# A change to a kernel

A Trainium2 kernel in raw Bass. Each change is traced through the code before it is run; then its result is given, and at the end why.

## The inputs

From the reference program:

~~~python
D_MODEL = 1024
BATCH = 1
SEQ = 256
DEPTH = 1
N_META = 16
RET_HEADS = 8
RET_QK_DIM = 128
RET_V_DIM = 128
RET_CHUNK = 128
ROPE_BASE = 10000.0
LRU_WIDTH = D_MODEL
LRU_BLOCKS = 4
LRU_BLOCK = LRU_WIDTH // LRU_BLOCKS
CONV_WIDTH = 4
LRU_C = 8.0
FFN_HIDDEN = ((8 * D_MODEL // 3 + 255) // 256) * 256
RET_QK = RET_HEADS * RET_QK_DIM
RET_V = RET_HEADS * RET_V_DIM
IN_COLS = 2 * RET_QK + 2 * RET_V + 2 * LRU_WIDTH + 2 * D_MODEL
NORM_EPS = 1e-6
CHUNK = 64
D_MIX = D_MODEL
D_MLSTM = D_MIX // 2
N_MLSTM_HEADS = 4
DH_MLSTM = D_MLSTM // N_MLSTM_HEADS
CONV_W = 4
D_GMLP = D_MIX - D_MLSTM
N_GMLP_GROUPS = 8
DG_GMLP = D_GMLP // N_GMLP_GROUPS
GMLP_BLOCK = 128
D_IN = 4 * D_MLSTM + 2 * N_MLSTM_HEADS + 2 * D_GMLP
N_EXPERT_GROUPS = 4
EXPERTS_PER_GROUP = 8
N_EXPERTS = N_EXPERT_GROUPS * EXPERTS_PER_GROUP
TOP_K = 2
D_FF_EXPERT = 512
MOE_BLOCK = 128
EPS = 1e-6
_drawn_inputs = setup_inputs
def setup_inputs(seed=0):
    out = dict(first_inputs(seed))
    for name, value in second_inputs(seed + 1).items():
        if name != "x":
            out[name + "_2"] = value
    return out
def setup_inputs(seed=0):
    import zlib
    import numpy as np
    out = dict(_drawn_inputs(seed))
    spreads = {}
    factors = {'lru_ba': 64.0,
     'lru_bx': 44.841,
     'b_igate_2': 64.0,
     'g_mlstm_out_2': 12.014,
     'g_gmlp_v_2': 49.28,
     'b_spatial_2': 64.0,
     'g_gmlp_out_2': 11.611,
     'b_router_group_2': 48.812,
     'b_router_expert_2': 24.703,
     'final_g_2': 8.382,
     'ffn_norm_w': 2.741,
     'norm2_g_2': 7.123}
    for name, (base, spread) in spreads.items():
        noise = np.random.default_rng([zlib.crc32(name.encode()), seed]).standard_normal(out[name].shape)
        drawn = base * np.exp(spread * noise) if base else spread * noise
        out[name] = __import__('jax').numpy.asarray(drawn.astype(out[name].dtype))
    for name, factor in factors.items():
        out[name] = (out[name] * factor).astype(out[name].dtype)
    return out
~~~

## The kernel

This version passes the check below. Parts that the changes do not touch are left out, as marked.

~~~python
from contextlib import ExitStack
import numpy as np
import concourse.bass as bass
from concourse import mybir
F32 = mybir.dt.float32
F32R = mybir.dt.float32r
ALU = mybir.AluOpType
ACT = mybir.ActivationFunctionType
AX = mybir.AxisListType
P = 128
D = 1024
KT = D // P
T = 256
NM = 16
# ... lines 15 to 21 left out
NS = 3
CAP = 64
NFIX = 4
PAIRS = (20, 16)
RSZ = 2200
NREG = 10
# ... lines 28 to 30 left out
ROWS2 = [("b_spatial_2", 8), ("g_mlstm_out_2", 4), ("g_gmlp_out_2", 4), ("final_norm_w", 8)]
def tables():
# ... lines 33 to 55 left out
    own = (np.arange(NE) < NFIX).astype(f)
    pl[:, 256:288] = own
    pl[:, 288:320] = own * CAP * np.arange(NE)
    pl[:, 320:352] = CAP * NFIX - CAP * own
# ... lines 60 to 62 left out
    above[:NFIX, 0] = BIG
    pl[:, 896:1024] = above.reshape(1, 128)
    blocks = np.tile(np.arange(40, dtype=f) - NFIX, (1, 1))
# ... lines 66 to 69 left out
class Tally:
    def __init__(self, sem):
        self.sem, self.n = sem, 0
# ... lines 73 to 121 left out
def build(nc, io, out):
    with ExitStack() as ctx:
        def sb(name, shape, dt=F32):
            return ctx.enter_context(nc.sbuf_tensor(name, shape, dt))
        def sem(name):
            return ctx.enter_context(nc.semaphore(name))
        ring = sb("ring", [P, NS, 4096])
        R = sb("R", [P, NREG, RSZ])
        xm = R[0:NM, 3, 0:1024]
        RB = sb("RB", [P, TT])
        par = sb("par", [P, 168])
        ident = sb("ident", [P, P])
        desc = R[:, 0, 2048:2112]
        wif = R[:, 0, 2112:2176].rearrange("p (k n) -> p k n", k=KT)
        wr = sb("wr", [P, KT, 36])
        rb = sb("rb", [P, 36])
        bif = sb("bif", [4, 2])
        sml = R[:, 5, 2048:2176]
        psum = [ctx.enter_context(nc.psum_tensor(f"pb{i}", [P, 512], F32)) for i in range(8)]
        with ExitStack() as cut:
            def sbr(name, shape):
                return cut.enter_context(nc.sbuf_tensor(name, shape, F32R))
            wh, wl = sbr("wh", [P, NW, 1024]), sbr("wl", [P, NW, 1024])
            ah, al = sbr("ah", [P, KT, TT]), sbr("al", [P, KT, TT])
            bh, bl = sbr("bh", [P, KT, T]), sbr("bl", [P, KT, T])
# ... lines 147 to 153 stand in the diff
        c1 = sb("c1", [P, 16])
        eid = sb("eid", [1, 40], mybir.dt.int32)
        live = sb("live", [1, 40], mybir.dt.int32)
        flag = sb("flag", [P, 1], mybir.dt.int32)
        def reg(i, cols=None, n=None):
            v = R[:, i, :]
            return v[:, 0:cols].rearrange("p (a b) -> p a b", a=n) if n else v
        def flat(v):
            return v.rearrange("p a b -> p (a b)")
        X = reg(0, 2048, 2)
        XC = X.rearrange("p t (h c) -> p t h c", h=2)
        prow = [R[:, 9, 0:128], R[:, 9, 128:256], R[:, 9, 256:384]]
        w_lru = R[:, 6:8, :].rearrange("p a b -> p (a b)")[:, 0:4096].rearrange("p (a g k n) -> p a g k n", a=2, g=4, k=2)
        XS = reg(2, 2048, 2)
        xsm = R[0:NM, 5, 0:1024]
        square = flat(st[:, 2:4, :])
        lruT = R[:, 4, 0:8 * 275].rearrange("p (a b) -> p a b", a=8)
        rotC, rotS = st[:, 0, 0:TT], st[:, 1, 0:TT]
        vm = st[0:NM, 2:4, :].rearrange("p a b -> p (a b)")
        cT, rT, iT = reg(3, 8 * TT, 8), reg(8, 8 * TT, 8), reg(9, 8 * TT, 8)
        aT, tT = reg(4, 8 * TT, 8), reg(2, 8 * TT, 8)
        dec = reg(7)[:, 0:H1 * TT].rearrange("p (a b) -> p a b", a=H1)
        kT, qT, V = reg(1, 8 * TT, 8), reg(6, 2048, 8), reg(5, 2048, 2)
        O, GR, GA, GB = reg(4, 2048, 2), reg(8, 2048, 2), reg(5, 2048, 2), reg(2, 2048, 2)
        LG = reg(3, 2048, 8)
        ssq = sml[:, 48:64].rearrange("p (t h) -> p t h", t=2)
        zf = iT[:, :, NM:TT]
# ... lines 181 to 187 stand in the diff
        VE = R[:, 6, 0:2 * 4 * 132].rearrange("p (t h d) -> p t h d", t=2, h=4)
        SO, UG = reg(7, 1024, 2), R[:, 7, 1024:2048].rearrange("p (a b) -> p a b", a=2)
        VG = reg(1, 1024, 2)
        gif = sml[:, 112:128].rearrange("p (t c) -> p t c", t=2)
        acol = sml[:, 64:80].rearrange("p (t x h) -> p t x h", t=2, x=2)
        WS = R[:, 3, 0:1024].rearrange("p (g t) -> p g t", g=8)
        Y = reg(2, 2048, 2)
        yss, vss, gss = sml[:, 80:88], sml[:, 88:90], sml[:, 90:106]
        tab, c40 = R[:, 6, 1024:2048], R[0:1, 6, 2048:2088]
        xT = R[:, 3, 0:2048].rearrange("p (k t) -> p k t", k=8)
        XH = flat(al)[:, 0:2048].rearrange("p (a k q) -> p a k q", a=2, k=KT)
        XL = flat(bh).rearrange("p (a k q) -> p a k q", a=2, k=KT)
        X8 = X.rearrange("p a (q k) -> p a k q", k=KT)
        U, ONE, OWN, OWN64, START, ONE32, IOTA, ABOVE = (tab[:, a:b] for a, b in (
            (0, 128), (128, 256), (256, 288), (288, 320), (320, 352), (352, 384), (384, 896), (896, 1024)))
        def rows(j):
            v = R[0:4, 9, 1024:2048] if j < 4 else R[0:4, 6, 1056:2080]
            return v.rearrange("p (j t) -> p j t", j=4)[:, j % 4, :]
        def gates2(i):
            return tmpb[:, i - 1, :]
# ... lines 208 to 210 left out
        for page, names in enumerate((ROWS0, ROWS1, ROWS2)):
            PAGE.append(sum(n for _, _, _, n in cuts))
            at = 0
            for name, n in names:
                col[name] = PAGE[page] + at
                cuts.append((name, page, at, n))
                at += n
        assert PAGE == [0, 8, P]
        n_page2 = at
        first_cut, cuts = cuts[0], cuts[1:]
        def pc(name, i=0):
            return par[:, col[name] + i:col[name] + i + 1]
        col["both_norms"] = P + n_page2
        g2rows = par[:, P + n_page2 + KT:P + n_page2 + 2 * KT]
        def par_rows(name):
            axes = ("a", "a b", "a b c")[len(io[name].shape) - 1]
# ... lines 227 to 234 stand in the diff
        s_sq, s_nv, s_np, s_xs, s_nt, s_nh, s_nl = (sem(n) for n in (
            "squares", "mean", "rstd", "x_scaled", "x_turned", "x_hi", "x_lo"))
        s_hi, s_lo, s_mm = sem("w_hi"), sem("w_lo"), sem("w_products")
        s_ea, s_ev = sem("out_by_act"), sem("out_by_dve")
        s_conv, s_gm, s_gate = (sem(n) for n in ("conv", "gate_products", "gates"))
        s_rbc, s_rbt, s_rb = (sem(n) for n in ("scales_wide", "scales_turned", "scales_rows"))
        s_sa, s_sc, s_sqr = sem("scan_act"), sem("scan_dve"), sem("scan_sqrt")
        s_qk = sem("qkT")
        s_hs, s_hd, s_ho, s_hc = (sem(n) for n in ("head_scores", "head_decayed", "head_out", "head_copied"))
        s_zg, s_zm, s_zh, s_zl = (sem(n) for n in ("z_gelu", "z_product", "z_hi", "z_lo"))
        s_on, s_op, s_og = sem("o_mean"), sem("o_rstd"), sem("o_gated")
        s_gt, s_gh, s_gl = sem("go_turned"), sem("go_hi"), sem("go_lo")
        s_m, s_mt, s_mh, s_ml = sem("mixed"), sem("mixed_turned"), sem("mixed_hi"), sem("mixed_lo")
        s_ft, s_fh, s_fl, s_h2 = (sem(n) for n in ("hidden_turned", "hidden_hi", "hidden_lo", "residual"))
        s_f1, s_f1a, s_f1p = sem("final_dve"), sem("final_squares"), sem("final_rstd")
        s_dn, s_xh, s_xl = sem("down_half"), sem("x_normed_hi"), sem("x_normed_lo")
        s_w8h, s_w8l, s_gif, s_gia = sem("if_hi"), sem("if_lo"), sem("if_products"), sem("if_copied")
        s_qt, s_qc, s_cq, s_cs = sem("qk_turned"), sem("qk_copied"), sem("qk_conv"), sem("qk_silu")
        s_ra, s_rd, s_rc, s_rr = sem("rows_act"), sem("rows_dve"), sem("rows_turned"), sem("rows_columns")
        s_wt, s_ws = sem("ws_turned"), sem("ws_masked")
        s_ms, s_md, s_me, s_mo, s_my = (sem(n) for n in ("m_scores", "m_weights", "m_exp", "m_out", "m_scaled"))
        s_vs, s_vn, s_vp, s_sp, s_gy = (sem(n) for n in ("vg_squares", "vg_dve", "vg_rstd", "spatial", "gated"))
        s_y, s_yp, s_yt, s_yh, s_yl = (sem(n) for n in ("y_dve", "y_rstd", "y_turned", "y_hi", "y_lo"))
        s_one = sem("ones")
        s_lg, s_rt_d, s_rt_a, s_rk = sem("logits"), sem("route_dve"), sem("route_act"), sem("ranks")
        s_sel, s_gx, s_xga, s_xgd = sem("selected"), sem("gathered"), sem("gather_act"), sem("gather_dve")
        s_ch, s_sg, s_hp, s_htp, s_ht = (sem(n) for n in ("chunk_used", "silu", "hidden", "hid_turned", "hidT"))
        s_ypa, s_ypd, s_cb, s_sw, s_swp, s_swt = (sem(n) for n in (
            "down_act", "down_dve", "combined", "sel_weights", "sel_turned", "swT"))
        s_pg, s_rx, s_rw, s_cf = (sem(n) for n in ("weight_positions", "route_exp_in", "route_weights", "route_flag"))
        s_eid, s_ln, s_lp, s_la = sem("block_experts"), sem("last_dve"), sem("last_rstd"), sem("last_squares")
# ... lines 266 to 295 left out
            for i, b, x in zip(tiles, banks or tiles, by):
                if x in "AD":
                    n_out[x] += 1
                    OUT[name, i] = ((s_ea if x == "A" else s_ev), n_out[x])
                if banks:
                    PRIOR[name, i] = OUT.get(user.get(b))
                    user[b] = (name, i)
        def pieces_of(name):
            return PIECES[NAMES.index(name)]
# ... lines 305 to 318 stand in the diff
        def halves(p, NQ):
            return p in (0, NQ - 1)
        def chunk_view(m):
            return slot_view(chunk_slot(m)).rearrange("p j (k n) -> p j k n", k=4 if m % 6 < 4 else 2)
        def chunk_row(m, kk):
            v = slot_view(chunk_slot(m))
            if m % 6 < 4:
                return v[:, kk // 4, kk % 4 * 512:kk % 4 * 512 + 512]
            return v[:, kk // 2, kk % 2 * 1024:kk % 2 * 1024 + 1024]
        def chunk_here(m, NQ):
            s = chunk_slot(m)
            dense = len([i for i in range(1, N0) if i % NS == s]) if s < NS else 0
            loads = sum(2 if halves(x // 6, NQ) else 1 for x in range(m + 1) if chunk_slot(x) == s)
            return s_ring[s], 16 * dense + 16 * loads
        def chunk_source(m):
            p, x = divmod(m, 6)
            if x < 4:
                return io[("w_gate_2", "w_up_2")[x % 2]][0], p, 8, 4 * (x // 2), 4
            return io["w_down_2"][0], p, 4, 2 * (x - 4), 2
        def whole_source(m):
            x = m % 6
            return io[("w_gate_2", "w_up_2", "w_down_2")[x // 2]][0], x % 2
# ... lines 341 to 350 stand in the diff
        def ring_piece(c):
            i, k, kn, _ = pieces[c]
            if NAMES[i] in COLUMNS:
                return ring_view(i)[:, :, k * P:(k + 1) * P]
            return ring_view(i)[:, k:k + kn, :]
        def cut_view(t, c):
            _, _, kn, n = pieces[c]
            return t[:, c % NW, 0:kn * n].rearrange("p (k n) -> p k n", k=kn)
        def sync(e):
# ... lines 360 to 368 left out
            for name, page, at, n in cuts[1::2]:
                e.dma_start(prow[page][at:at + n, :], par_rows(name)).then_inc(s_par, 16)
            for i, (w, k0, kn, c0, n) in enumerate(chunks):
                if i == 0:
                    continue
                if i >= NS:
                    e.wait_ge(s_lo, PIECES[i - NS][-1] + 1)
                src = w[k0 * P:(k0 + kn) * P, c0:c0 + n].rearrange("(k p) n -> p k n", p=P)
                e.dma_start(ring_view(i), src).then_inc(s_ring[i % NS], 16)
            def fixed(m, NQ):
                if not halves(m // 6, NQ):
                    w, j = whole_source(m)
                    e.dma_start(whole_run(m), whole_rows(w[m // 6 * 2 + j], m, 8 if m % 6 < 4 else 4)).then_inc(
                        s_ring[chunk_slot(m)], 16)
                    return
                w, p, per, k0, kn = chunk_source(m)
                for j in range(2):
                    v = w[2 * p + j].rearrange("(p k) n -> p k n", k=per)[:, k0:k0 + kn, :]
                    e.dma_start(chunk_view(m)[:, j], v).then_inc(s_ring[chunk_slot(m)], 16)
            e.wait_ge(s_lo, PIECES[N0 - 3][-1] + 1)
            fixed(0, PAIRS[0])
            e.wait_ge(s_y, N_YN)
            fixed(1, PAIRS[0])
            fixed(2, PAIRS[0])
            e.wait_ge(s_lo, PIECES[N0 - 2][-1] + 1)
            fixed(3, PAIRS[0])
            e.wait_ge(s_lo, PIECES[N0 - 1][-1] + 1)
            fixed(4, PAIRS[0])
# ... lines 397 to 413 stand in the diff
                    if halves(p, NQ):
                        for j in range(2):
                            v = w[bass.ds(which[j], 1)].rearrange("a (p k) n -> p (a k) n", k=per)[:, k0:k0 + kn, :]
                            e.dma_start(chunk_view(m)[:, j], v, cond=used[j] == 1, cond_hint=True).then_inc(
                                s_ring[chunk_slot(m)], 16)
                        continue
                    w, j = whole_source(m)
# ... lines 421 to 426 stand in the diff
                e.wait_ge(s_out, 32)
            e.wait_ge(s_cf, 2)
            over = e.value_load(flag[0:1, 0:1], min_val=0, max_val=1)
            with e.If(over == 1):
                experts(PAIRS[0])
            with e.Else():
                experts(PAIRS[1])
        def gpsimd(e):
            def power(v, m=P):
# ... lines 436 to 445 left out
            for dst, src in (
# ... lines 447 to 450 left out
                    (rb[:, 0:4], io["b_router_group_2"].partition_broadcast(P)[:, 0, :]),
                    (rb[:, 4:36], io["b_router_expert_2"].partition_broadcast(P)[:, 0, :]),
                    (bif[:, 0:1], io["b_igate_2"].rearrange("a h -> h a")),
                    (bif[:, 1:2], io["b_fgate_2"].rearrange("a h -> h a")),
                    (g2rows, io["norm2_g_2"].rearrange("a (p k) -> p (a k)", k=KT))):
                e.dma_start(dst, src).then_inc(s_c, 16)
            e.wait_ge(s_gm, 16)
            e.dma_start(reg(7)[:, 0:H1 * TT], io["dec"]).then_inc(s_dec, 16)
            e.wait_ge(s_on, 1)
            power(sml[:, 48:64]).then_inc(s_op, 1)
            e.wait_ge(s_nv, 4)
            power(sml[:, 1:3]).then_inc(s_np, 1)
# ... lines 463 to 470 stand in the diff
            e.wait_ge(s_f1, 6)
            power(sml[:, 1:3]).then_inc(s_f1p, 1)
            e.wait_ge(s_vn, 1)
            power(vss).then_inc(s_vp, 1)
            e.wait_ge(s_y, 3)
            power(gss).then_inc(s_yp, 1)
            e.wait_ge(s_y, 9)
            power(yss).then_inc(s_yp, 1)
            e.wait_ge(s_y, N_YN)
            e.dma_start(tab, io["place"]).then_inc(s_c3, 16)
            e.dma_start(c40, io["blocks"]).then_inc(s_c3, 16)
# ... lines 482 to 493 left out
        def tensor(e):
# ... lines 495 to 519 left out
            def columns(name, q, x):
                c, b = pieces_of(name)[q], PROJ[NAMES.index(name)][2][q]
                a, at = (0, 0) if name[0] == "k" or name[:3] == "lru" else (NM, 256 * (q % 2) if name[0] == "q" else 0)
                h, l = cut_view(wh, c), cut_view(wl, c)
                o = psum[b][:, at:at + TT - a]
# ... lines 525 to 536 left out
            def norm_turn():
                for k in range(KT):
# ... lines 539 to 544 left out
                    at = 0
                    for i in range(3):
                        m = SPAN[i][1]
                        src = (xm if i == 0 else X[:, i - 1, :])[:, k * P:(k + 1) * P]
                        t = turn(psum[3 + k % 5][:, at:at + m], src, m)
                        at += m
# ... lines 551 to 584 left out
            def values(h):
# ... lines 586 to 592 left out
                e.matmul(psum[b][:, 0:P], tmpb[:, s, 0:128], V[:, 0, hv], start=False, stop=True)
                e.matmul(psum[b][:, P:2 * P], st[0:NM, s, P:2 * P], vm[:, hv], start=True, stop=False)
                e.matmul(psum[b][:, P:2 * P], tmpb[:, s, 128:256], V[:, 0, hv], start=False, stop=False)
                e.matmul(psum[b][:, P:2 * P], tmpb[:, s, 256:384], V[:, 1, hv], start=False, stop=True).then_inc(s_ho, 1)
            e.wait_ge(s_nl, 8)
            for q in range(4):
# ... lines 599 to 603 left out
                if q == 2:
                    e.wait_ge(s_rbc, 3)
                    for i in range(3):
                        a, m = SPAN[i]
                        t = turn(psum[6][:, a:a + m], tmpb[0:m, 0, i * P:(i + 1) * P], m)
# ... lines 609 to 685 left out
            def x_turn(name, j0, banks):
                for i in (1, 2):
                    e.wait_ge(*OUT[name, i])
                turn4(banks[0], X, j0).then_inc(s_nt, 2)
                turn4(banks[1], X, j0 + 2).then_inc(s_nt, 2)
# ... lines 691 to 748 left out
            turn4(2, X, 0).then_inc(s_nt, 2)
            turn4(6, X, 2).then_inc(s_nt, 2)
            e.wait_ge(s_h2, 4)
            turn4(5, X, 4).then_inc(s_nt, 2)
            turn4(7, X, 6).then_inc(s_nt, 2)
# ... lines 754 to 768 left out
                if g == 3:
                    e.wait_ge(s_qc, 1)
                turn4((5, 6, 7, 5)[g], QK, 2 * g).then_inc(s_qt, 1)
            def gate_rows():
                e.wait_ge(s_gia, 1)
                for x in range(2):
                    for i in range(2):
                        t = turn(psum[2][0:4, x * 256 + i * P:x * 256 + (i + 1) * P], gif[:, i, 4 * x:4 * x + 4], P)
                t.then_inc(s_rc, 1)
# ... lines 778 to 784 stand in the diff
                t.then_inc(s_rc, 1)
            def ws_turn(half):
                e.wait_ge(s_spa, 16)
                if half == 0:
                    e.wait_ge(s_qc, 4)
                b = 6 + half
                for g in range(4):
                    t = turn(psum[b][:, g * P:(g + 1) * P], wsp[:, 4 * half + g, :], P)
                t.then_inc(s_wt, 1)
# ... lines 794 to 803 left out
            def m_values(h):
                s, b = h % 2, 6 + h % 2
                w = tmpb[:, s, :]
# ... lines 807 to 885 left out
            t.then_inc(s_lg, 1)
            CH = st[:, 0, :].rearrange("p (a i n) -> p a i n", a=8, i=2)[:, 6]
            e.wait_ge(s_rt_d, N_CH)
            e.wait_ge(s_c3, 32)
            e.matmul(psum[1][:, 32:96].rearrange("p (a n) -> p a n", a=2), ONE,
                     CH[:, 0:1, :].broadcast_to([P, 2, 32]), start=True, stop=False)
# ... lines 892 to 894 left out
            def experts(NQ):
                SEL, SELT, WCOL, XG, YH, YL, SW, HP, HT = expert_tiles()
                NG = NQ // 2
# ... lines 898 to 915 left out
                def weights_turn(g):
                    e.wait_ge(s_sw, 4 * g + 4)
                    e.wait_ge(s_hp, 2 * g + 1)
                    for c in range(2):
                        for i in range(2):
                            t = turn(psum[1][:, (2 * c + i) * P:(2 * c + i + 1) * P], SW[:, i, c * P:(c + 1) * P], P)
                    t.then_inc(s_swp, 1)
                def products(m, b):
# ... lines 924 to 926 left out
                    e.wait_ge(*chunk_here(m, NQ))
# ... lines 928 to 933 left out
                    t.then_inc(s_ch, 1)
                def whole(p, x, b):
                    g, off = p // 2, (p % 2) * P
                    for j in range(2):
                        e.wait_ge(*chunk_here(6 * p + 2 * x + j, NQ))
# ... lines 939 to 943 left out
                    t.then_inc(s_ch, 2)
                def whole_down(p, more):
                    e.wait_ge(s_ht, p + 1)
                    for j in range(2):
                        e.wait_ge(*chunk_here(6 * p + 4 + j, NQ))
                    for n in range(2):
# ... lines 950 to 953 left out
                        for kk in range(4):
                            for j in range(2):
                                t = e.matmul(psum[3 - n][64 * j:64 * j + 64, :], HT[:, kk, 64 * j:64 * j + 64],
                                             chunk_row(6 * p + 4 + j, kk)[:, 512 * n:512 * n + 512], start=kk == 0,
                                             stop=kk == 3)
                    t.then_inc(s_ch, 2)
                def hidden_turn(p):
                    e.wait_ge(s_hp, p + 1)
# ... lines 962 to 965 left out
                    for k in range(4):
                        t = turn(psum[3][:, k * P:(k + 1) * P], HP[:, k::4], P)
# ... lines 968 to 976 left out
                def last_down(p):
                    e.wait_ge(s_ht, p + 1)
                    e.wait_ge(s_ypd, 2 * p)
                    for n in range(2):
                        for c in range(2):
                            w = chunk_view(6 * p + 4 + c)
                            if n == 0:
                                e.wait_ge(*chunk_here(6 * p + 4 + c, NQ))
                            for k in range(2):
                                kk = 2 * c + k
                                for j in range(2):
                                    t = e.matmul(psum[3 - n][64 * j:64 * j + 64, :], HT[:, kk, 64 * j:64 * j + 64],
                                                 w[:, j, k, 512 * n:512 * n + 512], start=kk == 0, stop=kk == 3)
                        t.then_inc(s_ch, 1)
# ... lines 991 to 997 left out
                def down(p, more):
                    e.wait_ge(s_ht, p + 1)
                    for c in range(2):
                        m = 6 * p + 4 + c
                        w = chunk_view(m)
                        e.wait_ge(*chunk_here(m, NQ))
                        for n in range(2):
# ... lines 1005 to 1009 left out
                            for k in range(2):
                                kk = 2 * c + k
                                for j in range(2):
                                    t = e.matmul(psum[3 - n][64 * j:64 * j + 64, :], HT[:, kk, 64 * j:64 * j + 64],
                                                 w[:, j, k, 512 * n:512 * n + 512], start=kk == 0, stop=kk == 3)
                        t.then_inc(s_ch, 1)
                e.wait_ge(s_rt_d, N_POS)
                e.wait_ge(s_xl, 2)
                for p in range(NQ):
                    g = p // 2 + 1
                    more = g < NG
                    if p:
                        e.wait_ge(s_hp, p)
                    if not halves(p, NQ):
# ... lines 1024 to 1027 left out
                    for h in range(2) if halves(p, NQ) else ():
# ... lines 1029 to 1047 left out
                        down(p, more)
                    elif p < NQ - 1:
                        whole_down(p, more)
                    else:
                        last_down(p)
            e.wait_ge(s_cf, 2)
            over = e.value_load(flag[0:1, 0:1], min_val=0, max_val=1)
            with e.If(over == 1):
                experts(PAIRS[0])
# ... lines 1057 to 1066 stand in the diff
            def total(src, dst, m=P, w=D):
                return e.activation(square[0:m, 0:w], src, ACT.Square, accum_out=dst)
            state = [0]
            def hi():
                c = state[0]
                if c == len(pieces):
                    return
                state[0] += 1
                i, k, kn, n = pieces[c]
# ... lines 1076 to 1095 left out
            for name, page, at, n in cuts[0::2]:
                e.dma_start(prow[page][at:at + n, :], par_rows(name)).then_inc(s_par, 16)
# ... lines 1098 to 1105 left out
            for i in range(3):
# ... lines 1107 to 1112 left out
                total(xm if i == 0 else X[:, i - 1, :], sml[0:m, i:i + 1], m).then_inc(s_sq, 1)
# ... lines 1114 to 1192 left out
            gate_out("gr0", GR, 0, ACT.Silu, True)
# ... lines 1194 to 1197 left out
            gate_out("gr1", GR, 1, ACT.Silu, True)
# ... lines 1199 to 1254 left out
            for i in (1, 2):
                e.wait_ge(*OUT["wo1", i])
                e.wait_ge(s_sq, 2 + i)
                total(X[:, i - 1, :], sml[:, i:i + 1]).then_inc(s_sq, 1)
# ... lines 1259 to 1264 left out
            for j in range(7):
                n = 512 if j < 5 else 256
                if j < 6:
# ... lines 1268 to 1276 left out
                    for i in (1, 2):
# ... lines 1278 to 1280 left out
                        e.activation(gates2(i)[:, 0:n], psum[i - 1][:, 0:n], ACT.Silu, scale=sml[:, i:i + 1]).then_inc(s_ea, 1)
# ... lines 1282 to 1291 left out
            for i in range(2):
# ... lines 1293 to 1296 left out
                total(X[:, i, :], sml[:, 108 + i:109 + i]).then_inc(s_f1a, 1)
# ... lines 1298 to 1333 left out
            e.activation(flat(cqT), flat(cqT), ACT.Silu).then_inc(s_cs, 1)
# ... lines 1335 to 1339 left out
            def m_exp(h):
                e.wait_ge(s_md, 2 * h + 1)
                e.activation(tmpb[:, h % 2, 0:384], tmpb[:, h % 2, 0:384], ACT.Exp).then_inc(s_me, 1)
# ... lines 1343 to 1371 left out
            for i in (1, 2):
                e.wait_ge(*OUT["o21", i])
                e.wait_ge(*((s_sq, 6) if i == 2 else (s_vs, 2)))
                total(X[:, i - 1, :], sml[:, i:i + 1]).then_inc(s_sq, 1)
# ... lines 1376 to 1378 left out
            M = st[:, 0, :].rearrange("p (a i n) -> p a i n", a=8, i=2)
# ... lines 1380 to 1383 left out
            def experts(NQ):
                SEL, SELT, WCOL, XG, YH, YL, SW, HP, HT = expert_tiles()
                NG = NQ // 2
                def gather_out(g, kk):
                    e.wait_ge(s_gx, 4 * g + kk + 1)
                    if g >= 2:
                        e.wait_ge(s_ch, 12 * g - 14)
                    for k in (2 * kk, 2 * kk + 1):
                        t = e.activation(XG[g % 2][:, k, :], psum[2][:, (k % 2) * 256:(k % 2 + 1) * 256], Copy,
                                         scale=g2rows[:, k:k + 1])
                    t.then_inc(s_xga, 1)
                for p in range(NQ):
                    g = p // 2 + 1
                    more = g < NG
                    if p == 0:
                        gather_out(0, 0)
                        gather_out(0, 2)
# ... lines 1401 to 1407 stand in the diff
                    if p:
                        e.wait_ge(s_cb, 2 * p)
                    for n in range(2):
                        e.wait_ge(s_ch, 6 * p + 5 + n if p == NQ - 1 else 6 * p + 6)
                        e.activation(YH[:, n * 512:(n + 1) * 512], psum[3 - n][:, :], Copy,
                                     scale=WCOL[:, p % 2:p % 2 + 1]).then_inc(s_ypa, 1)
                for i in range(2):
                    e.wait_ge(s_ln, 3 + i)
                    if i:
                        e.wait_ge(s_la, 1)
                    total(X[:, i, :], sml[:, 110 + i:111 + i]).then_inc(s_la, 1)
            e.wait_ge(s_cf, 2)
            over = e.value_load(flag[0:1, 0:1], min_val=0, max_val=1)
            with e.If(over == 1):
                experts(PAIRS[0])
            with e.Else():
                experts(PAIRS[1])
        def vector(e):
# ... lines 1426 to 1465 left out
            def parameters():
# ... lines 1467 to 1469 left out
                e.tensor_tensor(par[:, P + n_page2:P + n_page2 + 8], par[:, col["final_norm_w"]:col["final_norm_w"] + 8],
# ... lines 1471 to 1485 left out
            def scales_wide():
                e.wait_ge(s_np, 3)
                for i in range(3):
                    m = SPAN[i][1]
                    e.tensor_copy(tmpb[0:m, 0, i * P:(i + 1) * P], sml[0:m, i:i + 1].broadcast_to([m, P])).then_inc(s_rbc, 1)
# ... lines 1491 to 1527 left out
            def rotate(name, q):
                h = 4 * int(name[1]) + q
                b = PROJ[NAMES.index(name)][2][q]
                if name[0] == "q":
                    n, o = 2, qT[:, h - 1:h + 1, :]
                    x, w = (v.rearrange("p (h t) -> p h t", h=2) for v in (psum[b][:, :], tmpb[:, h // 2 % 2, :]))
                    c, s = (v[:, NM:TT].unsqueeze(1).broadcast_to([P, 2, T]) for v in (rotC, rotS))
                else:
                    o, x, w, c, s = kT[:, h, :], psum[b][:, 0:TT], tmpb[:, h % 2, 0:TT], rotC, rotS
# ... lines 1537 to 1545 left out
            def decay(h):
# ... lines 1547 to 1553 left out
                e.tensor_tensor(tmpb[:, s, 0:256], psum[2][:, 256:512], dec[:, h, 0:256], mult)
                e.wait_ge(s_hs, 2 * h + 2)
                e.tensor_tensor(tmpb[:, s, 256:384], psum[5][:, 0:128], dec[:, h, 0:128], mult).then_inc(s_hd, 1)
# ... lines 1557 to 1645 left out
            def o_norm(i):
# ... lines 1647 to 1653 left out
                e.tensor_tensor(o3, o3, ssq[:, i, :].unsqueeze(2).broadcast_to([P, 8, P]), mult).then_inc(s_og, 1)
# ... lines 1655 to 1700 left out
            def residual(name, c):
                for i in (1, 2):
                    v = X[:, i - 1, c * 512:(c + 1) * 512]
# ... lines 1704 to 1726 left out
            def hidden_lo(j):
                nk = (512 if j < 5 else 256) // P
                for i in (1, 2):
                    at = (slice(None), slice(4 * (j % 2), 4 * (j % 2) + nk), slice((i - 1) * P, i * P))
                    e.wait_ge(s_fh, 2 * j + i)
                    e.tensor_tensor(al[at], psum[1 + i][:, 0:nk * P].rearrange("p (a c) -> p a c", a=nk), ah[at],
# ... lines 1733 to 1760 left out
            for c in range(2):
                e.wait_ge(*((s_mm, ACC["dn5"]) if c else (s_dn, 1)))
                for i in range(2):
                    v = X[:, i, c * 512:(c + 1) * 512]
                    e.tensor_tensor(v, v, psum[4 + 2 * i + c][:, :], add).then_inc(s_h2, 1)
            x_lo(2, 0, 2, "both_norms")
            x_lo(2, 2, 6, "both_norms")
            lo()
            x_lo(2, 4, 5, "both_norms")
            lo()
            x_lo(2, 6, 7, "both_norms")
            e.wait_ge(s_w8h, 1)
            e.tensor_tensor(wl8[:, :, :], wif, wh8[:, :, :], sub).then_inc(s_w8l, 1)
# ... lines 1774 to 1780 stand in the diff
                    e.wait_ge(s_f1a, 2)
                    mean(s1, D).then_inc(s_f1, 1)
                if q == 2:
                    e.wait_ge(s_f1p, 1)
                    e.wait_ge(s_f1a, 4)
                    e.tensor_tensor(ss, ss, s1, mult).then_inc(s_f1, 1)
                    e.wait_ge(s_f1, 4)
                    e.tensor_tensor(ss, ss, s1, mult).then_inc(s_f1, 1)
                    e.wait_ge(s_f1, 5)
                    mean(ss, D).then_inc(s_f1, 1)
                    for i in range(2):
                        e.tensor_scalar(X[:, i, :], XS[:, i, :], s1[:, i:i + 1], None, mult).then_inc(s_f1, 1)
# ... lines 1793 to 1842 left out
            def ws_mask(half):
                e.wait_ge(s_wt, half + 1)
                e.tensor_tensor(WS[:, 4 * half:4 * half + 4, :], psum[6 + half][:, :].rearrange("p (g t) -> p g t", g=4),
                                tri.rearrange("p (a t) -> p a t", a=1).broadcast_to([P, 4, P]), mult).then_inc(s_ws, 1)
# ... lines 1847 to 1863 left out
            for i in range(2):
                e.scalar_tensor_tensor(VG[:, i, :], VG[:, i, :], vss[:, i:i + 1], gv, mult, mult).then_inc(s_vn, 1)
            def m_weights(h):
                s = h % 2
                w = tmpb[:, s, :]
# ... lines 1869 to 1901 left out
            def squares(half, sums, n, at):
                v = Y[:, :, 512 * half:512 * half + 512]
                e.tensor_tensor(sq, v, v, mult).then_inc(s_y, 1)
                e.wait_ge(s_y, at + 1)
                e.tensor_reduce(sums, sq.rearrange("p a (g c) -> p (a g) c", g=512 // n), AX.X, add).then_inc(s_y, 1)
                e.wait_ge(s_y, at + 2)
                mean(sums, n).then_inc(s_y, 1)
            def normed(half, sums, n):
                g_ = 512 // n
                for i in range(2):
                    v = Y[:, i, 512 * half:512 * half + 512].rearrange("p (g c) -> p g c", g=g_)
                    e.tensor_tensor(v, v, sums[:, g_ * i:g_ * i + g_].unsqueeze(2).broadcast_to([P, g_, n]),
# ... lines 1914 to 1967 left out
            M = st[:, 0, :].rearrange("p (a i n) -> p a i n", a=8, i=2)
# ... lines 1969 to 1974 left out
            def wide(c, n):
                return c1[:, c:c + 2].unsqueeze(2).broadcast_to([P, 2, n])
            e.wait_ge(s_c, 144)
            e.wait_ge(s_lg, 1)
# ... lines 1979 to 1983 left out
            dg4 = desc[:, 32:36].rearrange("p (a n) -> p a n", a=1).broadcast_to([P, 2, 4])
            d32 = desc[:, 0:32].rearrange("p (a n) -> p a n", a=1).broadcast_to([P, 2, 32])
            e.memset(st[:, 1, 256:257], 0.0)
            step(e.tensor_reduce(both(0), Lg, AX.X, ALU.max))
# ... lines 1988 to 1990 left out
            step(e.tensor_reduce(both(2), G, AX.X, ALU.max))
# ... lines 1992 to 1996 left out
            e.tensor_tensor(x4(A)[:, 0], x4(Le)[:, 0], B4[:, 0, :].unsqueeze(2).broadcast_to([P, 4, 8]), add)
            step(e.tensor_tensor(x4(A)[:, 1], x4(Le)[:, 1], B4[:, 1, :].unsqueeze(2).broadcast_to([P, 4, 8]), add))
            def first_max(oh, c):
                step(e.tensor_reduce(both(c), A, AX.X, ALU.max))
                step(e.tensor_tensor(oh, A, wide(c, 32), ALU.is_equal))
                step(e.tensor_tensor(oh, oh, d32, mult))
                step(e.tensor_reduce(both(c + 2), oh, AX.X, ALU.max))
# ... lines 2004 to 2010 left out
            CE, CI, BH, DD = M[:, 0, 0, :], M[:, 0, 1, :], M[:, 1, 0, :], M[:, 1, 1, :]
# ... lines 2012 to 2014 left out
            def row(v):
                return v.rearrange("p (a n) -> p a n", a=1).broadcast_to([P, 2, 32])
# ... lines 2017 to 2020 left out
            step(e.tensor_tensor(CMP, tot.unsqueeze(2).broadcast_to([P, 32, 4]), ABOVE.rearrange("p (e c) -> p e c", e=32),
                                 ALU.is_gt))
            step(e.tensor_reduce(CE, CMP, AX.X, add))
            step(e.tensor_tensor_scan(EX[:, 1:32], ONE32[:, 0:31], CE[:, 0:31], 0.0, mult, add))
            e.tensor_tensor_scan(CI, ONE32, CE, 0.0, mult, add).then_inc(s_cf, 1)
            step(e.scalar_tensor_tensor(BH, EX, float(CAP), START, mult, add))
            e.wait_ge(s_cf, 1)
            e.tensor_scalar(flag[:, :], CI[:, 31:32], float(2 * PAIRS[1] - NFIX), None, ALU.is_gt).then_inc(s_cf, 1)
# ... lines 2029 to 2034 left out
            step(e.tensor_tensor(OH, OH, PV.unsqueeze(1).broadcast_to([P, 2, 2, 32]), mult))
            step(e.tensor_reduce(c1[:, 0:4].rearrange("p (a i) -> p a i", a=2), OH, AX.X, add))
            assert route.n == N_POS
            SEL, SELT, WCOL, XG, YH, YL, SW, HP, HT = expert_tiles()
            S2 = R[:, 6, 0:256]
# ... lines 2040 to 2052 left out
            def select_weights(g):
# ... lines 2054 to 2058 left out
                for i in range(2):
                    w = SW[:, i, :]
# ... lines 2061 to 2063 left out
                    e.tensor_scalar(S2, iota, q[:, 2 + i:3 + i], c1[:, 14 + i:15 + i], ALU.is_equal, mult).then_inc(s_sw, 1)
                    e.wait_ge(s_sw, 4 * g + 2 * i + 1)
                    e.tensor_tensor(w, w, S2, add).then_inc(s_sw, 1)
            def gather_out(g, kk):
                b = 3 if g == 0 else 2
                e.wait_ge(s_gx, 4 * g + kk + 1)
                if g >= 2:
                    e.wait_ge(s_ch, 12 * g - 14)
                for k in (2 * kk, 2 * kk + 1):
                    t = e.tensor_scalar(XG[g % 2][:, k, :], psum[b][:, (k % 2) * 256:(k % 2 + 1) * 256], g2rows[:, k:k + 1],
# ... lines 2074 to 2088 stand in the diff
            e.wait_ge(s_rt_a, 1)
            e.tensor_reduce(both(4), E4, AX.X, add).then_inc(s_rw, 1)
            e.wait_ge(s_rt_a, 2)
            e.tensor_scalar(both(12), both(14), 1.0, None, add).then_inc(s_rw, 1)
            e.wait_ge(s_rw, 2)
            e.reciprocal(both(4), both(4)).then_inc(s_rw, 1)
            e.reciprocal(both(12), both(12)).then_inc(s_rw, 1)
            e.wait_ge(s_rw, 4)
            e.tensor_tensor(both(12), both(12), both(4), mult).then_inc(s_rw, 1)
# ... lines 2098 to 2104 left out
            def experts(NQ):
                NG = NQ // 2
                def weights_out(g):
# ... lines 2108 to 2110 left out
                    e.tensor_reduce(WCOL, psum[1][:, :].rearrange("p (c t) -> p c t", c=2), AX.X, ALU.max)
                    e.tensor_scalar(SELT, psum[1][:, :].rearrange("p (c t) -> p c t", c=2), 0.0, None,
                                    ALU.is_gt).then_inc(s_swt, 1)
                for p in range(NQ):
                    g = p // 2 + 1
                    more = g < NG
                    if p % 2:
                        if more:
                            select_weights(g)
                        if g + 1 < NG:
                            select(g + 1)
                    e.wait_ge(s_ch, 6 * p + 4)
# ... lines 2123 to 2129 stand in the diff
                    e.tensor_copy(HT, psum[3][:, :].rearrange("p (k n) -> p k n", k=4)).then_inc(s_ht, 1)
                    if more:
                        gather_out(g, 2 * (p % 2) + 1)
                    if p == 0:
                        block_experts()
                    if p % 2 == 0:
                        weights_out(p // 2)
                    for n in range(2):
                        e.wait_ge(s_ypa, 2 * p + n + 1)
                        e.scalar_tensor_tensor(YL[:, n * 512:(n + 1) * 512], psum[3 - n][:, :], WCOL[:, p % 2:p % 2 + 1],
                                               YH[:, n * 512:(n + 1) * 512], mult, sub).then_inc(s_ypd, 1)
                for n in range(2):
                    e.wait_ge(s_cb, 2 * NQ - 1 + n)
                    for i in range(2):
                        v = X[:, i, n * 512:(n + 1) * 512]
                        e.tensor_tensor(v, v, psum[4 + 2 * i + n][:, :], add).then_inc(s_ln, 1)
# ... lines 2146 to 2151 stand in the diff
            over = e.value_load(flag[0:1, 0:1], min_val=0, max_val=1)
            with e.If(over == 1):
                experts(PAIRS[0])
            with e.Else():
                experts(PAIRS[1])
        block = ctx.enter_context(nc.Block())
        block.sync(sync)
        block.gpsimd(gpsimd)
        block.scalar(scalar)
        block.vector(vector)
        block.tensor(tensor)
_INS = ["x", "meta_tokens", "mix_norm_w", "w_in", "conv_w", "conv_b", "lru_wa", "lru_ba", "lru_wx", "lru_bx",
        "lru_lambda", "w_branch_ret", "w_branch_lru", "w_out", "ffn_norm_w", "w_ffn_in", "w_ffn_out",
        "final_norm_w", "norm1_g_2", "w_in_2", "conv_qk_2", "b_igate_2", "b_fgate_2", "g_mlstm_out_2", "g_gmlp_v_2",
        "w_spatial_2", "b_spatial_2", "g_gmlp_out_2", "w_out_2", "norm2_g_2", "w_router_group_2",
        "b_router_group_2", "w_router_expert_2", "b_router_expert_2", "w_gate_2", "w_up_2", "w_down_2", "final_g_2"]
# ... lines 2168 to 2171 left out
    arrays, io = {}, {}
# ... lines 2173 to 2182 left out
~~~

## The check

Each version is built for the chip and then run in the instruction-level simulator with its race detector on. The run must end, and the outputs must be finite and agree with the reference within bounds. A version can fail by a data race, a semaphore race, a deadlock, NaN or inf, wrong values, a read of memory that it has not written, or a refusal by the build. The simulator fills memory that was never written with NaN and refuses most reads of bytes that still belong to an earlier tile.

## Change 1, to the kernel above

~~~diff
--- before.py
+++ after.py
@@ -147,7 +147,7 @@
             st = cut.enter_context(nc.sbuf_tensor("st", [P, 4, 512], F32))
         ext, stay = sb("ext", [P, 8192]), sb("stay", [P, 6400])
         selt, sel2 = sb("selt", [P, 2, T], F32R), sb("sel2", [P, 2, 2, T], F32R)
-        fill = sb("fill", [P, 512])
+        silu = sb("silu", [P, 512])
         tmpb = sb("tmpb", [P, 2, 512])
         wh8, wl8 = sb("wh8", [P, KT, 8], F32R), sb("wl8", [P, KT, 8], F32R)
         den = sb("den", [P, 8])
@@ -181,7 +181,7 @@
         spl, nspl, tmp8, ttt = sml[:, 16:24], sml[:, 24:32], sml[:, 32:40], sml[:, 40:48]
         neg, tri = R[:, 8, 0:256], R[:, 8, 256:384]
         sel = R[0:4, 8, 384:896].rearrange("p (h m) -> p h m", h=4)
-        gv, fg, fnw = R[:, 8, 896:1408], R[:, 9, 0:1024], R[:, 3, 0:1024]
+        gv, fg, fnw = R[:, 8, 896:1408], R[:, 2, 0:1024], R[:, 3, 0:1024]
         wsp = R[:, 1, 1024:2048].rearrange("p (g s) -> p g s", g=8)
         sq = reg(1)[:, 1024:2048].rearrange("p (a b) -> p a b", a=2)
         QK, qkT, cqT = reg(3, 2048, 2), R[:, 4, 0:8 * 259].rearrange("p (a b) -> p a b", a=8), reg(5, 2048, 8)
@@ -227,8 +227,8 @@
             src = io[name].rearrange(f"{axes} -> ({axes})")
             return src.rearrange("(r p) -> r p", p=P)
         s_desc, s_x, s_par, s_lru, s_c, s_dec = (sem(n) for n in ("d_desc", "d_x", "d_par", "d_lru", "d_c", "d_dec"))
-        s_spa, s_c2, s_c3, s_out = (sem(n) for n in ("d_spa", "d_c2", "d_c3", "d_out"))
-        s_ring = [sem(f"d_ring{i}") for i in range(NS + 4)]
+        s_spa, s_c2, s_c3, s_out, s_fg = (sem(n) for n in ("d_spa", "d_c2", "d_c3", "d_out", "d_final_g"))
+        s_ring = [sem(f"d_ring{i}") for i in range(NS + 5)]
         s_xc, s_first, s_mix = [sem("d_x_left"), sem("d_x_right")], [sem(f"d_first{i}") for i in range(4)], sem("d_mix")
         s_rots = sem("rot_scaled")
         s_part, s_parT, s_lpad, s_spl, s_spa_ = (sem(n) for n in ("par_turned", "par_columns", "lru_pad", "splus", "splus_act"))
@@ -305,14 +305,16 @@
         def ring_turn(i):
             return s_ring[i % NS], 16 * (i // NS + (1 if i % NS else 0))
         ra_, rb_, rc_ = ((N0 + i) % NS for i in range(NS))
-        slots = [ra_, NS + 3, NS + 2, rb_, rc_, NS, NS + 1]
+        slots = [ra_, NS + 3, NS + 2, rb_, rc_, NS, NS + 1, NS + 4]
         def chunk_slot(m):
-            return slots[m % 7]
+            return slots[m % 8]
         def slot_view(s):
             if s < NS:
                 return ring[:, s, :].rearrange("p (j n) -> p j n", j=2)
             if s == NS + 2:
                 return R[:, 1:5:3, 0:2048]
+            if s == NS + 4:
+                return R[:, 3:10:6, 0:2048]
             if s == NS + 3:
                 return R[:, 7:9, :].rearrange("p a b -> p (a b)")[:, 0:4096].rearrange("p (j n) -> p j n", j=2)
             return ext[:, (s - NS) * 4096:(s - NS + 1) * 4096].rearrange("p (j n) -> p j n", j=2)
@@ -341,10 +343,10 @@
         def whole_run(m):
             s = chunk_slot(m)
             v = slot_view(s)
-            return v if s == NS + 2 else v.rearrange("p j n -> p (j n)")
+            return v if s in (NS + 2, NS + 4) else v.rearrange("p j n -> p (j n)")
         def whole_rows(w, m, per):
             v = w.rearrange("(p k) n -> p (k n)", k=per)
-            return v.rearrange("p (j n) -> p j n", j=2) if chunk_slot(m) == NS + 2 else v
+            return v.rearrange("p (j n) -> p j n", j=2) if chunk_slot(m) in (NS + 2, NS + 4) else v
         def ring_view(i):
             _, _, kn, _, n = chunks[i]
             return ring[:, i % NS, 0:kn * n].rearrange("p (k n) -> p k n", k=kn)
@@ -397,17 +399,19 @@
             e.wait_ge(s_mm, ACC["o21"])
             fixed(5, PAIRS[0])
             fixed(6, PAIRS[0])
+            e.wait_ge(s_lg, 1)
+            fixed(7, PAIRS[0])
             def experts(NQ):
                 which, used = [None, None], [None, None]
-                for m in range(7, 6 * NQ):
-                    e.wait_ge(s_ch, m - 6)
+                for m in range(8, 6 * NQ):
+                    e.wait_ge(s_ch, m - 7)
                     w, p, per, k0, kn = chunk_source(m)
                     if 2 * p < NFIX:
                         fixed(m, NQ)
                         continue
                     if m % 6 == 0:
                         if p == NFIX // 2:
-                            e.wait_ge(s_eid, 4)
+                            e.wait_ge(s_eid, 8)
                         for j in range(2):
                             which[j] = e.value_load(eid[0:1, 2 * p + j:2 * p + j + 1], min_val=0, max_val=NE - 1)
                             used[j] = e.value_load(live[0:1, 2 * p + j:2 * p + j + 1], min_val=0, max_val=1)
@@ -421,6 +425,8 @@
                     v = w[bass.ds(which[j], 1)].rearrange("a r n -> (a r) n")
                     e.dma_start(whole_run(m), whole_rows(v, m, 8 if m % 6 < 4 else 4), cond=used[j] == 1,
                                 cond_hint=True).then_inc(s_ring[chunk_slot(m)], 16)
+                e.wait_ge(s_ch, 6 * (NQ - 2))
+                e.dma_start(fg, io["final_g_2"].rearrange("(a n) -> a n", a=1).partition_broadcast(P)[:, 0, :]).then_inc(s_fg, 16)
                 for i in range(2):
                     e.wait_ge(s_ln, 7 + i)
                     e.dma_start(out[0, i * P:(i + 1) * P, :], X[:, i, :]).then_inc(s_out, 16)
@@ -463,8 +469,7 @@
             e.dma_start(wsp, io["w_spatial_2"][0].rearrange("g t s -> t g s")).then_inc(s_spa, 16)
             for dst, src in ((neg, io["neg"]), (tri, io["tri"]), (R[0:4, 8, 384:896], io["sel"][0:4, :]),
                              (gv, io["g_gmlp_v_2"].partition_broadcast(P)[:, 0, :]),
-                             (fnw, io["final_norm_w"].rearrange("(a n) -> a n", a=1).partition_broadcast(P)[:, 0, :]),
-                             (fg, io["final_g_2"].rearrange("(a n) -> a n", a=1).partition_broadcast(P)[:, 0, :])):
+                             (fnw, io["final_norm_w"].rearrange("(a n) -> a n", a=1).partition_broadcast(P)[:, 0, :])):
                 e.dma_start(dst, src).then_inc(s_c2, 16)
             e.wait_ge(s_f1, 3)
             power(sml[:, 108:110]).then_inc(s_f1p, 1)
@@ -778,7 +783,7 @@
             def rows_turned():
                 e.wait_ge(s_rd, 10)
                 e.wait_ge(s_ra, 3)
-                e.wait_ge(s_c2, 96)
+                e.wait_ge(s_c2, 80)
                 for i in range(2):
                     turn(psum[2][:, 8 * i:8 * i + 4], rows(5)[:, i * P:(i + 1) * P], 4)
                     t = turn(psum[2][:, 8 * i + 4:8 * i + 8], rows(0)[:, i * P:(i + 1) * P], 4)
@@ -1057,10 +1062,10 @@
             with e.Else():
                 experts(PAIRS[1])
         def expert_tiles():
-            SW, WCOL = R[:, 3, 1536:2048].rearrange("p (i n) -> p i n", i=2), sml[:, 16:18]
+            SW, WCOL = R[:, 6, 512:1024].rearrange("p (i n) -> p i n", i=2), sml[:, 16:18]
             XG = [R[:, a, 0:2048].rearrange("p (k n) -> p k n", k=8) for a in (2, 5)]
             YH, YL = flat(bl)[:, 0:1024], flat(bl)[:, 1024:2048]
-            HT = R[:, 3, 0:512].rearrange("p (k n) -> p k n", k=4)
+            HT = tmpb[:, 1, :].rearrange("p (k n) -> p k n", k=4)
             return sel2[:, :, :, :], selt[:, :, :], WCOL, XG, YH, YL, SW, tmpb[:, 0, :], HT
         def scalar(e):
             Copy = ACT.Copy
@@ -1401,7 +1406,7 @@
                     e.wait_ge(s_ch, 6 * p + (3 if halves(p, NQ) else 2))
                     if p:
                         e.wait_ge(s_hp, p)
-                    e.activation(R[:, 3, 512:1024], psum[0][:, :], ACT.Silu).then_inc(s_sg, 1)
+                    e.activation(silu[:, :], psum[0][:, :], ACT.Silu).then_inc(s_sg, 1)
                     if more:
                         gather_out(g, 2 * (p % 2))
                     e.wait_ge(s_swt, p // 2 + 1)
@@ -1774,7 +1779,7 @@
             s1, ss = sml[:, 108:110], sml[:, 1:3]
             def scales(q):
                 if q == 0:
-                    e.wait_ge(s_c2, 96)
+                    e.wait_ge(s_c2, 80)
                     for i in range(2):
                         e.wait_ge(s_h2, 3 + i)
                         e.tensor_tensor(XS[:, i, :], X[:, i, :], fnw, mult).then_inc(s_f1, 1)
@@ -2074,15 +2079,17 @@
                                         None, mult)
                 t.then_inc(s_xgd, 1)
             def block_experts():
-                n = 40 - NFIX
-                cmp = R[0:1, 9, 1024:1024 + 32 * n].rearrange("p (b e) -> p b e", b=n)
-                ef = R[0:1, 6, 2088:2088 + n]
-                e.tensor_tensor(cmp, c40[0:1, NFIX:40].unsqueeze(2).broadcast_to([1, n, 32]),
-                                CI[0:1, :].rearrange("p (a n) -> p a n", a=1).broadcast_to([1, n, 32]),
-                                ALU.is_ge).then_inc(s_eid, 1)
-                e.wait_ge(s_eid, 1)
-                e.tensor_reduce(ef, cmp, AX.X, add).then_inc(s_eid, 1)
-                e.wait_ge(s_eid, 2)
+                n = 12
+                cmp = R[0:1, 6, 1024:1024 + 32 * n].rearrange("p (b e) -> p b e", b=n)
+                ef = R[0:1, 6, 2088:2088 + 40 - NFIX]
+                for r in range(3):
+                    at = NFIX + n * r
+                    e.tensor_tensor(cmp, c40[0:1, at:at + n].unsqueeze(2).broadcast_to([1, n, 32]),
+                                    CI[0:1, :].rearrange("p (a n) -> p a n", a=1).broadcast_to([1, n, 32]),
+                                    ALU.is_ge).then_inc(s_eid, 1)
+                    e.wait_ge(s_eid, 2 * r + 1)
+                    e.tensor_reduce(ef[:, n * r:n * r + n], cmp, AX.X, add).then_inc(s_eid, 1)
+                e.wait_ge(s_eid, 6)
                 e.tensor_scalar(eid[:, NFIX:40], ef, float(NE - 1), None, ALU.min).then_inc(s_eid, 1)
                 e.tensor_scalar(live[:, NFIX:40], ef, float(NE - 1), None, ALU.is_le).then_inc(s_eid, 1)
             select(0)
@@ -2123,7 +2130,7 @@
                     e.wait_ge(s_sg, p + 1)
                     if p:
                         e.wait_ge(s_htp, p)
-                    e.tensor_tensor(HP, R[:, 3, 512:1024], psum[1][:, :], mult).then_inc(s_hp, 1)
+                    e.tensor_tensor(HP, silu[:, :], psum[1][:, :], mult).then_inc(s_hp, 1)
                     e.wait_ge(s_htp, p + 1)
                     if p:
                         e.wait_ge(s_ch, 6 * p)
@@ -2146,6 +2153,7 @@
                 for i in range(2):
                     e.wait_ge(s_la, i + 1)
                     mean(sml[:, 110 + i:111 + i], D).then_inc(s_ln, 1)
+                e.wait_ge(s_fg, 16)
                 for i in range(2):
                     e.wait_ge(s_lp, i + 1)
                     e.scalar_tensor_tensor(X[:, i, :], X[:, i, :], sml[:, 110 + i:111 + i], fg, mult, mult).then_inc(s_ln, 1)
~~~

### Trace

1. Hunks in order.
 - `fill` becomes `silu`, same [P,512] F32.
 - `fg` moves from `R[:, 9, 0:1024]` to `R[:, 2, 0:1024]`.
 - New semaphore `s_fg`, and one more `s_ring`.
 - `slots` gets an eighth entry NS+4, viewed as `R[:, 3:10:6, 0:2048]` (R rows 3 and 9). `chunk_slot` uses m % 8. `whole_run`/`whole_rows` keep the j dimension for it.
 - Sync: `fixed(7)` after `s_lg` 1; loop from 8 with wait m-7; `s_eid` 4 becomes 8; late DMA of `fg`.
 - Gpsimd: the `fg` DMA leaves the `s_c2` list. PE and DVE waits go from 96 to 80.
 - `SW` to `R[:, 6, 512:1024]`, `HT` to `tmpb[:, 1, :]`, Silu result to `silu`.
 - `block_experts` runs three rounds of 12 in `R[0:1, 6, 1024:1408]`.
 - DVE waits `s_fg` 16 before the last scaling.

2. Does renaming `fill` leave a stale use? No printed line uses `fill`. Any use would sit in left-out lines, so this stays unseen. The size is unchanged, so no space changes. For `silu`, ACT writes it after `e.wait_ge(s_hp, p)`, so pair p-1's product has read it. DVE reads it after `e.wait_ge(s_sg, p + 1)`. Written before read, in both directions.

3. Slot geometry. `3:10:6` picks rows 3 and 9, each 2048 of RSZ 2200 columns: [P,2,2048], 4096 values. Dimension 0 remains the partition and the step between j is 6*2200 elements inside the partition's row of R, which is in bounds. `whole_rows` gives the source (p, 2, 2048): for per=8, 8*512 = 4096; for per=4, 4*1024 = 4096. Shapes agree. `chunk_view` and `chunk_row` index j and then inside 2048, so they do not assume that the halves adjoin.

4. Ring accounting. Load m reuses the slot of chunk m-8, and `e.wait_ge(s_ch, m - 7)` asks for chunks 0..m-8.
 - m=8: s_ch 1, chunk 0 finished in pair 0, which increments per chunk.
 - m=14: s_ch 7; pair 1's first whole stage adds 2, giving 8, so chunks 6 and 7 are finished.
 - m=119 (NQ=20): s_ch 112, chunk 111 belongs to pair 18, which steps by 2 to 112.
 The last pair's unusual increments in `last_down` guard no later load. `chunk_here` sums over the new `chunk_slot`, so chunk 7 waits for 16 on `s_ring[NS+4]`, chunk 15 for 32. Chunk 7 has p=1, which is whole under either NQ, so `fixed(7, PAIRS[0])` fits both branches. With five rings past NS, index NS+4 exists.

5. Is row 3 free at `fixed(7)`? `xT` occupies `R[:, 3, 0:2048]` and feeds the logits; `t.then_inc(s_lg, 1)` closes that block. The Trainium skill's TensorE page says MATMULs finish in program order, so the completed `s_lg` covers earlier PE reads. Earlier holders (`WS`, `fnw`, `QK`) precede it. The old tenants after this point were `HT`, the Silu result and `SW`; all three move.

6. Is row 9 free? Old `fg` leaves. `rows(j)` for j < 4 uses partitions 0-3, columns 1024:2048; of them PE turns `rows(0)` in `rows_turned`, after `s_rd` 10 and `s_ra` 3, long before the logits. `prow` and `iT` belong to the first layer. Old `cmp` moves. Some routing temporaries have left-out definitions, so nothing further can be said; no printed line puts one in rows 3 or 9.

7. `fg` in row 2 shares bytes with `XG[0]`. NG is 10 or 8, so the last group is 9 or 7: odd, in row 5. The last even group, NG-2, serves pairs NQ-4 and NQ-3. `e.wait_ge(s_ch, 6 * (NQ - 2))` is 108 for NQ=20, exactly the end of pair NQ-3, so PE has read `XG[0]` for the last time. Its writers, ACT and DVE gathers, came before those products. No gather for g=NG occurs because `more` is false. Sync has already waited for 6*NQ-8, a larger count, so this adds no stall.

8. Reader of `fg`: `e.wait_ge(s_fg, 16)` precedes `scalar_tensor_tensor(... fg ...)`. One branch runs and issues one DMA of 16. Sync issues it before `e.wait_ge(s_ln, 7 + i)`; `s_ln` reaches 4 from the residual adds and 6 from the means, then 7 and 8 from the stage that needs `fg`. No cycle. The copy is a plain F32 load with a repeated source, which the skill's DMA page allows.

9. `s_c2`: neg, tri, sel, gv and fnw make five DMAs, 80. Both printed waits say 80. An unprinted wait for 96 would hang; none is printed.

10. `SW` at `R[:, 6, 512:1024]`: S2 ends at 256, `tab` starts at 1024. `VE` covers 0:1056 but is a mixer operand; `tab` itself overlaps its end and loads after `N_YN`, so `VE` is dead by then. `SW` has the same shape and type as before, read by the transposes.

11. `HT` in `tmpb[:, 1, :]`: `HP` is `tmpb[:, 0, :]`, so disjoint. 512 values give [P,4,128]. The PSUM bank copied is unchanged. DVE rewrites it only after `e.wait_ge(s_ch, 6 * p)`, when the previous down products are finished. Pair 0 has no such wait; earlier uses (`m_values`, `gates2`) end well before the logits, on which DVE has waited. Closed.

12. `cmp` takes partition 0 of `tab[:, 0:384]`, that is U, ONE, OWN, OWN64, START and ONE32, ending at 1408 where IOTA begins. Are any still needed? START is read for `BH`, ONE32 for `CI`, both before `experts`. ONE is read by PE count matmuls; their results feed the totals that DVE compares against `ABOVE` before `experts`. The remaining selection uses `iota`, in the untouched part if it is the table's. No printed expert line reads the overwritten columns.

13. Rounds: at = 4, 16, 28, so `c40` ends at 40 and `ef` slices are 0:12, 12:24, 24:36. Waits are 1, 3, 5, then 6; two more increments give 8, matching sync. Count 3 needs round 0's compare and reduce plus round 1's compare, so no other set meets it.

14. Round 1's compare overwrites `cmp` with no wait for round 0's reduce. Could it overtake the read? Both are DVE instructions; the skill's PSUM page calls the queue strict FIFO, and its VectorE page describes the flush after every op as delaying the next start, and warns only that a read after a write needs a semaphore. Here the read comes first, and the write streams the same addresses behind it. The read-after-write direction has its wait in every round, and `ef` is read only after 6. Closed, though it is the thinnest ordering.

15. Could sync stall on `s_eid` 8? It is needed at m=12. By then chunks up to 11, all of pairs 0 and 1, are issued, and DVE reaches `block_experts` in pair 0 after `HT` and `gather_out(1, 1)`, which need no chunk of pair 2. Progress holds.

16. Weighing: no printed line yields a fault. What remains is unseen: another use of `fill`, a wait of 96, or a temporary in rows 3, 6 or 9. The riskiest new access is the slot over rows 3 and 9, closed by `e.wait_ge(s_lg, 1)` and the removal of every printed tenant; next is `fg` over `XG[0]`, closed by the odd last group. The forecast is a pass.

Verdict before the run: it passes the check (chance of passing: 79 in 100).

### Result

The version failed with a data race.

~~~text
RaceCondition: Single-core race (core 0)
WRITE(R) without proper synchronization with prior op READ(R) which is DVE instruction #645, but this WRITE is only synchronized with DVE instructions through #644.
Prior Instruction I-5793 : DVE TensorReduce wait:S[block_experts]>=1 out=[dt.float32@R_set+15288:[[22000, 1], [1, 12]]] in=[dt.float32@R_set+14224:[[22000, 1], [32, 12], [1, 32]]] op=AluOpType.add axis=AxisListType.X  update:S[block_experts]++1
Current Instruction I-5794 : DVE TensorTensor out=[dt.float32@R_set+14224:[[22000, 1], [1, 384]]] in=[dt.float32@R_set+15264:[[22000, 1], [1, 12], [0, 32]], dt.float32@st_set+32:[[2048, 1], [0, 12], [1, 32]]] op=AluOpType.is_ge  update:S[block_experts]++1
~~~

## Trying a fix

Instruction I-5793 is the round 0 `tensor_reduce` of `block_experts`, which reads the 384 values of `cmp`. I-5794 is the round 1 compare, which overwrites those values from the same address, 14224. The write is synchronized with DVE only through #644, while the reduce is #645. The sole wait in the loop, `e.wait_ge(s_eid, 2 * r + 1)`, stands between a compare and its reduce; nothing stands between a reduce and the next compare. The new line `for r in range(3):` set this off by reusing `cmp`. Step 14 saw this ordering but closed it by queue order, which leaves the read's completion unproved. Each compare after the first needs a wait for the previous reduce, count `2 * r`. Rounds 1 and 2 share the slip, so the wait belongs inside the loop; separate buffers would take more columns.

~~~diff
--- before.py
+++ after.py
@@ -2085,4 +2085,6 @@
                 for r in range(3):
                     at = NFIX + n * r
+                    if r:
+                        e.wait_ge(s_eid, 2 * r)
                     e.tensor_tensor(cmp, c40[0:1, at:at + n].unsqueeze(2).broadcast_to([1, n, 32]),
                                     CI[0:1, :].rearrange("p (a n) -> p a n", a=1).broadcast_to([1, n, 32]),
~~~

Rounds 1 and 2 now wait for counts 2 and 4, which require the previous compare and reduce to have completed. Both increments precede the wait in the DVE queue, so it cannot deadlock, and the final total of 8 is unchanged. No space is added. The remaining risk is a fault later in the run, hidden so far: the late `fg` copy over `XG[0]`, or the new slot in rows 3 and 9. The printed waits appear to cover both. Chance of passing: 89 in 100.

The patched version passed the check.

The passing run confirms that the missing order was the fault and that no other one lay behind it in this check; the patched version was not run on a chip. The patch cures it: each rewrite of `cmp` now follows the completed read of the round before. It keeps the whole change.

## Why change 1 failed

The rule is the checker's: the place of two instructions in the DVE queue does not order a write after a read, and a semaphore wait that covers the read does. Before the change `cmp` was written once and read once, so no rewrite needed that order.

Whether a chip would go wrong without the wait was not run and is unclear; the Trainium skill's VectorE page measures stale data for a read after a write.

The trace in hindsight. Step 14 asked the right question and closed it wrongly: "the write streams the same addresses behind it". It took issue order plus the flush for completion. The Trainium skill's VectorE page qualifies the flush: a next op that is not held starts earlier. A strict FIFO gives the order of issue; it does not show the read complete when the next write starts.

The check fails a version by "a data race", so the question was whether a wait stood between the read and the rewrite, and `tensor_reduce` already raised `s_eid` to the 2 and 4 that the patched version awaits. Step 16 then ranked the slot and `fg` as the riskiest accesses and left out the ordering that step 14 had called thinnest. The counts in steps 4, 7, 9 and 13 hold on recounting.

To carry over. When a single DVE pass is split into rounds that reuse one scratch buffer, look for a semaphore wait before each rewrite that covers the previous round's last read; the wait between write and read in a round does not cover it, and issue order did not satisfy this checker.
